# Transformer block: two attention branches, gated mixing and routed expert feed-forward

A Trainium2 kernel in Tile, and a series of changes to it. Each change is traced through the code, then its result is given.

The kernel computes one block for 256 tokens: normalised projections, twelve attention units, gated mixing with an output projection, and a routed expert layer whose results are scattered into the `acc` banks. `line` lists weight pieces that `load()`, `hi()`, `lo()` and `go()` advance: a DMA, a high part on ScalarE, a low part on VectorE, and one matmul half per row tile on TensorE. `bg` and `bg2` hold closures, and each `spot()` pops one from the front, from `bg` first, so small steps run between matmul halves. Tiles of one tag share `bufs` slots, PSUM tags rotate through `bank`, and tile dependencies order the engines. Experts run in pairs: each pair's rows are added into `acc` by `scatter`, and the residual held as `xH` and `xL` is added into the same banks.

## The inputs

The reference program's inputs, by name, type and shape:

~~~text
x: float32 [1, 256, 1024]
norm_mix_g: float32 [1, 1024]
w_in: float32 [1, 1024, 4896]
b_forget: float32 [1, 8]
fox_q_g: float32 [1, 64]
fox_k_g: float32 [1, 64]
nsa_q_g: float32 [1, 64]
nsa_k_g: float32 [1, 64]
cmp_k_w1: float32 [1, 2048, 256]
cmp_k_w2: float32 [1, 256, 64]
cmp_k_pos: float32 [1, 32, 64]
cmp_v_w1: float32 [1, 2048, 256]
cmp_v_w2: float32 [1, 256, 64]
cmp_v_pos: float32 [1, 32, 64]
w_fox_up: float32 [1, 512, 1024]
w_nsa_up: float32 [1, 512, 1024]
w_out: float32 [1, 1024, 1024]
norm_ffn_g: float32 [1, 1024]
w_group: float32 [1, 1024, 4]
b_group: float32 [1, 4]
w_router: float32 [1, 1024, 16]
b_router: float32 [1, 16]
w_gate: float32 [1, 16, 1024, 512]
w_up: float32 [1, 16, 1024, 512]
w_down: float32 [1, 16, 512, 1024]
~~~

## The kernel

This version passes the check below. Parts that the changes do not touch are left out, as marked.

~~~python
from contextlib import ExitStack
import concourse.bass as bass
import concourse.tile as tile
from concourse import mybir
from concourse.masks import make_identity
from concourse._compat import with_exitstack
F32 = mybir.dt.float32
F32R = mybir.dt.float32r
BF16 = mybir.dt.bfloat16
I32 = mybir.dt.int32
AF = mybir.ActivationFunctionType
ALU = mybir.AluOpType
AX = mybir.AxisListType
PSUM = bass.MemoryType.PSUM
EPS = 1e-6
BIG = 1e30
S = 256
D = 1024
DI = 4896
NS = (5, 8, 2, 1, 1, 1)
FINE = 4
LATE = 3, 10, 11
CAP = FULL = 64
C_FQ, C_FK, C_FV, C_FF, C_NQ, C_KC, C_KW, C_GA, C_GB = 0, 512, 1024, 1536, 1544, 2056, 2568, 2848, 3872
@with_exitstack
def block_kernel(ctx, tc, a, out, dbg=None):
    nc = tc.nc
    V, A, G, T = nc.vector, nc.scalar, nc.gpsimd, nc.tensor
    stages = [ctx.enter_context(ExitStack()) for _ in range(7)]
    keep = ctx.enter_context(tc.tile_pool(name="keep", bufs=1))
    ps = ctx.enter_context(tc.tile_pool(name="ps", bufs=1, space=PSUM))
    names = {"o": ["o0"], "tp": ["tp0", "tp1"], "s": ["s0", "s1"], "z": ["z0", "z1", "z2"]}
    mws = [ctx.enter_context(tc.tile_pool(name="mw0", bufs=1, side="right"))]
    act = stages[0].enter_context(tc.tile_pool(name="act", bufs=1, reuse_waits="tile"))
    wp = stages[0].enter_context(tc.tile_pool(name="wp", bufs=1, reuse_waits="tile"))
    wp1 = stages[4].enter_context(tc.tile_pool(name="wp1", bufs=1, reuse_waits="tile"))
    wraw = [stages[i].enter_context(tc.tile_pool(name=f"wraw{i}", bufs=1, reuse_waits="tile")) for i in (3, 5)]
    act0 = stages[6].enter_context(tc.tile_pool(name="act0", bufs=1, reuse_waits="tile"))
    late = stages[2].enter_context(tc.tile_pool(name="late", bufs=1, reuse_waits="tile"))
    at = stages[1].enter_context(tc.tile_pool(name="at", bufs=1, reuse_waits="tile"))
    wk = stages[1].enter_context(tc.tile_pool(name="wk", bufs=2, reuse_waits="tile"))
    def bank(shape, kind, dt=F32):
        tag = names[kind].pop(0)
        names[kind].append(tag)
        return ps.tile(shape, dt, name=tag, tag=tag)
    def bcast(ap, n):
        return bass.AP(tensor=ap.tensor, offset=ap.offset, ap=[[0, 128], [1, n]])
    x_all = keep.tile([128, 2, D], F32, name="x", tag="x")
    x_sb = [x_all[:, t] for t in range(2)]
    gmr = at.tile([16, 128], F32, name="gmr")
    ident = keep.tile([128, 128], F32, name="ident")
    dist = at.tile([128, 256], F32, name="dist")
    w_in = a["w_in"][0].rearrange("(k p) n -> p k n", p=128)
    gT = keep.tile([128, 16], F32, name="gT")
# ... lines 55 to 60 left out
    def add_slots(pool, n):
        for _ in range(n):
            slots_.append((pool, f"m{len(slots_)}"))
    def load_expert(i):
        pr, m, c, e = i // 12, i // 4 % 3, i // 2 % 2, i % 2
        j, fine = i - sum(l < i for l in LATE), False
        if i in LATE:
            w = (wk, rt, lw)[LATE.index(i)].tile([128, 4, 512], F32, name="wl", tag=("gh", "yy", "wl")[LATE.index(i)])
        else:
            pool, tag = slots_[j % len(slots_)]
            fine = 0 <= j - len(slots_) < FINE
            w = first[j - len(slots_)] if fine else pool.tile([128, 4, 512], F32, name=tag, tag=tag)
            if j < FINE:
                first.append(w)
        src = a[("w_gate", "w_up", "w_down")[m]][0, 2 * pr + e].rearrange("(k p) n -> p k n", p=128)
        src = src[:, c * 4:c * 4 + 4] if m < 2 else src[:, :, c * 512:c * 512 + 512]
        if i >= 90:
            rest.append((w, src))
            parts = () if e == 0 else ((0, 2), (2, 4)) if i < 95 else ((0, 2), (2, 3), (3, 4))
            for k0, k1 in parts:
                for w_, src_ in rest:
                    nc.sync.dma_start(out=w_[:, k0:k1], in_=src_[:, k0:k1])
            if e == 1:
                rest.clear()
        else:
            for k0, k1 in ((0, 2), (2, 4)) if fine else ((0, 4),):
                nc.sync.dma_start(out=w[:, k0:k1], in_=src[:, k0:k1])
        tiles.setdefault((2 * pr + e, m), {})[c] = w
    def rsqrt(y, v, n, nm):
        u = at.tile([128, 32], F32, name="rs_u", bufs=2)
        P = v.shape[0]
        V.tensor_scalar(y.bitcast(I32), v.bitcast(I32), -0.5, float(0x5f3759df), op0=ALU.mult, op1=ALU.add)
        for _ in range(3):
            V.scalar_tensor_tensor(u[:P, :n], y, -0.5, y, op0=ALU.mult, op1=ALU.mult)
            V.tensor_tensor(u[:P, :n], u[:P, :n], v, op=ALU.mult)
            V.scalar_tensor_tensor(y, u[:P, :n], 1.5, y, op0=ALU.add, op1=ALU.mult)
    def rms_ops(r):
# ... lines 98 to 100 left out
        return [lambda: V.tensor_scalar(y.bitcast(I32), v.bitcast(I32), -0.5, float(0x5f3759df), op0=ALU.mult, op1=ALU.add),
                lambda: (nw[0](), V.tensor_scalar(v4, v, 0.25, None, op0=ALU.mult)), ny,
                lambda: (nw[1](), V.tensor_scalar(v16, v, 0.0625, None, op0=ALU.mult)), ny, nw[2], ny]
    def split(Ht, Lt, src, eng=None):
        A.activation(Ht, src, AF.Copy)
        (eng or V).tensor_tensor(Lt, src, Ht.bitcast(F32), op=ALU.subtract)
    npc = {"wH": 1, "wL": 1, "raw": -1}
    def piece_of(kind):
        npc[kind] += 1
        i = npc[kind] % 3
        return (wp, wp1, wp)[i].tile([128, 2, 512], F32R, name=kind, tag=f"{kind}{i}")
    def raw_of():
        npc["raw"] += 1
        return wraw[1 - npc["raw"] // 2 % 2].tile([128, 2, 512], F32, name="raw", bufs=2)
    line = []
    done_ = {"load": 0, "hi": 0, "lo": 0, "half": 0}
    def next_of(what):
        i = done_[what]
        done_[what] += 1
        return line[i] if i < len(line) else None
    def load(n=1):
        for _ in range(n):
            P = next_of("load")
            if P:
                P["raw"] = raw_of()
                nc.sync.dma_start(out=P["raw"], in_=P["ap"])
    def hi():
        P = next_of("hi")
        if P:
            P["H"] = piece_of("wH")
            A.activation(P["H"], P["raw"], AF.Copy)
    def lo(eng=None):
        P = next_of("lo")
        if P:
            P["L"] = piece_of("wL")
            (eng or V).tensor_tensor(P["L"], P["raw"], P["H"].bitcast(F32), op=ALU.subtract)
    def go():
        i = done_["half"]
        done_["half"] += 1
        if i < 2 * len(line):
            P = line[i // 2]
            P["mm"](i % 2, P)
    def row_chunk(ap, K, lH, lL, done):
        p = []
        def mm(k0):
            def f(t, P):
                if k0 == 0:
                    p.append(bank([128, 512], "z"))
                ts = slice(t * 128, t * 128 + 128)
                for k in (k0, k0 + 1):
                    T.matmul(p[t], lH[k // 4][:, k % 4, ts], P["H"][:, k - k0], start=(k == 0), stop=False)
                    T.matmul(p[t], lH[k // 4][:, k % 4, ts], P["L"][:, k - k0], start=False, stop=False)
                    T.matmul(p[t], lL[k // 4][:, k % 4, ts], P["H"][:, k - k0], start=False, stop=(k == K - 1))
                if k0 == K - 2:
                    done(t, p[t])
            return f
        for k0 in range(0, K, 2):
            line.append({"ap": ap[:, k0:k0 + 2], "mm": mm(k0)})
    hH = [pool.tile([128, 4, S], F32R, name="hH", tag="hH") for pool in (act0, act)]
    hL = [pool.tile([128, 4, S], F32R, name="hL", tag="hL") for pool in (act0, act)]
    st = at.tile([128, 2, 5], F32, name="st")
    rstd = at.tile([128, 2], F32, name="rstd")
    nrstd = at.tile([128, 2], F32, name="nrstd")
    spare = [mws[0].tile([128, 2, D], F32, name=f"m{i}", tag=f"m{i}") for i in range(5)]
    cdup = spare[0][:, 1].rearrange("p (t a e d) -> p t a e d", t=2, a=4, e=2)
    kraw = at.tile([128, 2, 2, 2, 64], F32, name="kraw")
    kss = at.tile([128, 2, 2, 2], F32, name="kss")
    v_s = at.tile([128, 2, 128], F32, name="v_s")
    v_w = at.tile([128, 2, 128], F32, name="v_w")
    warmer = keep.tile([128, 256], BF16, name="warmer")
    cold = bank([128, 512], "z")
    with tc.manual_schedule():
# ... lines 173 to 175 left out
        WA = []
# ... lines 177 to 191 left out
        dcmp = at.tile([128, 2, 16], F32, name="dcmp")
        G.iota(dcmp, pattern=[[128, 2], [-16, 16]], base=-31, channel_multiplier=1, allow_small_or_imprecise_dtypes=True)
        selv = at.tile([128, 8], F32, name="selv")
        for i in range(4):
            G.iota(selv[32 * i:32 * i + 32], pattern=[[-3, 8]], base=0, channel_multiplier=1, allow_small_or_imprecise_dtypes=True)
        hm = at.tile([128, 8], F32, name="hm")
        G.iota(hm, pattern=[[-16, 8]], base=0, channel_multiplier=1, allow_small_or_imprecise_dtypes=True)
        slot = keep.tile([128, CAP], F32, name="slot")
        G.iota(slot, pattern=[[1, CAP]], base=-1000, channel_multiplier=0, allow_small_or_imprecise_dtypes=True)
        pmc = at.tile([128, 128], F32, name="pmc")
        G.iota(pmc, pattern=[[1, 128]], base=0, channel_multiplier=-1, allow_small_or_imprecise_dtypes=True)
        small = at.tile([36, 128], F32, name="small")
# ... lines 204 to 207 left out
        bfo = at.tile([128, 8], F32, name="bfo")
        nc.sync.dma_start(out=bfo, in_=bcast(a["b_forget"], 8))
        w2 = at.tile([128, 2, 2, 64], F32, name="w2")
        for i, nm in enumerate(("cmp_k_w2", "cmp_v_w2")):
            nc.sync.dma_start(out=w2[:, i], in_=a[nm][0].rearrange("(c p) d -> p c d", p=128))
        wr = keep.tile([128, 8, 20], F32, name="wr")
        nc.sync.dma_start(out=wr[:, :, 0:4], in_=a["w_group"][0].rearrange("(k p) n -> p k n", p=128))
        nc.sync.dma_start(out=wr[:, :, 4:20], in_=a["w_router"][0].rearrange("(k p) n -> p k n", p=128))
        brt = keep.tile([128, 20], F32, name="brt")
# ... lines 217 to 221 left out
        def heat(n):
            for i in range(n):
                T.matmul(cold[:, 0:256], warmer[:, 0:128], warmer, start=True, stop=True, skip_group_check=True)
# ... lines 225 to 229 left out
        def flip(k):
            hp[k] = bank([128, 256], ("tp", "s")[k % 2])
            for t in range(2):
                T.transpose(hp[k][:, t * 128:t * 128 + 128], x_sb[t][:, k * 128:(k + 1) * 128], ident)
        pA = [bank([128, 512], "z") for t in range(2)]
        def norm(src, k, ts):
            A.activation(hH[k // 4][:, k % 4, ts], src, AF.Copy, scale=g_mix[:, k:k + 1])
            V.scalar_tensor_tensor(hL[k // 4][:, k % 4, ts], src, g_mix[:, k:k + 1], hH[k // 4][:, k % 4, ts].bitcast(F32), op0=ALU.mult, op1=ALU.subtract)
# ... lines 238 to 243 left out
        LA = [piece_of("wL")]
# ... lines 245 to 266 left out
        def steps(n):
            for f in rms[:n]:
                f()
            del rms[:n]
# ... lines 271 to 300 left out
    identb = keep.tile([128, 128], BF16, name="identb")
    V.tensor_copy(identb, ident)
    cmask = at.tile([128, 256], F32, name="cmask")
    V.tensor_scalar(cmask, dist, 0.0, BIG, op0=ALU.is_lt, op1=ALU.mult)
    tri = at.tile([128, 128], F32, name="tri")
    V.tensor_scalar(tri, dist[:, 128:256], 0.0, None, op0=ALU.is_le)
    ones = at.tile([128, 128], F32, name="ones")
    V.memset(ones, 1.0)
    alibi = at.tile([128, 8, 256], BF16, name="alibi")
    far = wk.tile([128, 256], F32, name="far", tag="ob")
# ... lines 311 to 313 left out
    mcmp = at.tile([128, 2, 16], F32, name="mcmp")
    V.tensor_scalar(mcmp, dcmp, 0.0, BIG, op0=ALU.is_lt, op1=ALU.mult)
    alic = at.tile([128, 2, 8, 16], F32, name="alic")
    for h in range(8):
        V.scalar_tensor_tensor(alic[:, :, h], dcmp, 2.0 ** -(h + 1), mcmp, op0=ALU.mult, op1=ALU.max)
    anyv = at.tile([128, 2], F32, name="anyv")
    V.tensor_scalar(anyv, dcmp[:, :, 0], 0.0, None, op0=ALU.is_ge)
    selt = at.tile([128, 8], F32, name="selt")
    V.tensor_scalar(selt, selv, 2.5, None, op0=ALU.is_lt)
    V.tensor_scalar(selv, selv, -0.5, None, op0=ALU.is_gt)
    sel = at.tile([128, 2, 8], BF16, name="sel")
# ... lines 325 to 328 left out
    hmt = at.tile([128, 8], F32, name="hmt")
# ... lines 330 to 334 left out
    before = keep.tile([128, 128], BF16, name="before")
# ... lines 336 to 338 left out
    half = keep.tile([128, 2, 3], F32, name="half")
# ... lines 340 to 342 left out
    smT = at.tile([128, 36], F32, name="smT")
# ... lines 344 to 347 left out
    gq = at.tile([128, 2], F32, name="gq")
# ... lines 349 to 351 left out
    hrstd = at.tile([128, 2], F32, name="hrstd")
    V.tensor_scalar(hrstd, rstd, 0.5, None, op0=ALU.mult)
    ngate = at.tile([128, 2, 24], F32, name="ngate")
    ffr = at.tile([128, 2, 8], F32, name="ffr")
    ng = ngate.rearrange("p t (h b) -> p t h b", b=3)
    nqT = at.tile([128, 4, S], F32, name="nqT")
    fqT = at.tile([128, 4, S], F32, name="fqT", tag="e3")
    fkT = at.tile([128, 4, S], F32, name="fkT", tag="e2")
    v_f = at.tile([128, 2, 512], F32, name="v_f")
    tg = [late.tile([128, 2, D], F32, name=f"tg{i}") for i in range(2)]
    oA = [late.tile([128, 4, S], F32R, name=f"oA{i}") for i in range(2)]
    oB = [late.tile([128, 4, S], F32R, name=f"oB{i}") for i in range(2)]
    kSW = at.tile([128, 2, 2, 256], F32, name="kSW")
    order = [i for i in range(96) if i not in LATE]
    bg = []
    bg2 = []
    def spot(n=1):
        for _ in range(n):
            if bg or bg2:
                (bg or bg2).pop(0)()
    def qk_heads(qT, gain):
        st_ = {}
        def squares(t):
            st_["sq"] = wk.tile([128, 8, 64], F32, name="sqq", bufs=1)
            A.activation(st_["sq"], st_["raw"][t], AF.Square)
        def sums(t):
            V.tensor_reduce(st_["ss"][:, t], st_["sq"], axis=AX.X, op=ALU.add)
        def roots():
            ssf = st_["ss"].rearrange("p t h -> p (t h)")
            V.tensor_scalar(ssf, ssf, 1.0 / 64, EPS, op0=ALU.mult, op1=ALU.add)
            st_["rs"] = wk.tile([128, 2, 8], F32, name="qrs")
            rsqrt(st_["rs"].rearrange("p t h -> p (t h)"), ssf, 16, "q")
        def scaled(t):
            V.tensor_tensor(st_["raw"][t], st_["raw"][t], st_["rs"][:, t, :, None].to_broadcast([128, 8, 64]), op=ALU.mult)
        def turned(t):
            p = bank([128, 4, 128], "tp")
            for j in range(4):
                T.transpose(p[:, j], st_["raw"][t][:, 2 * j:2 * j + 2].rearrange("p a d -> p (a d)"), ident)
            A.activation(qT[:, :, t * 128:t * 128 + 128], p, AF.Copy, scale=gain)
        def done(t, p):
            if t == 0:
                st_["raw"] = [wk.tile([128, 8, 64], F32, name="qraw", bufs=3) for _ in range(2)]
                st_["ss"] = wk.tile([128, 16], F32, name="qss").rearrange("p (t h) -> p t h", t=2)
            A.activation(st_["raw"][t], p.rearrange("p (h d) -> p h d", h=8), AF.Copy, scale=rstd[:, t:t + 1])
            if t == 0:
                bg.append(lambda: squares(0))
            else:
                bg.extend([lambda: (sums(0), squares(1)), nothing, lambda: (sums(1), roots()), lambda: (scaled(0), scaled(1)), nothing,
                           lambda: turned(0), lambda: turned(1)])
        return done
    def nothing():
        pass
    def gate_done(i, hf):
        def done(t, p):
            A.activation(tg[i][:, t, 512 * hf:512 * hf + 512], p, AF.Tanh, scale=hrstd[:, t:t + 1])
        return done
    def fv_done(t, p):
        A.activation(v_f[:, t], p, AF.Copy, scale=rstd[:, t:t + 1])
    def up_done(i, hf):
        def done(t, p):
            c = slice(512 * hf, 512 * hf + 512)
            m = tg[i][:, t, c]
            V.scalar_tensor_tensor(m, m, 1.0, p, op0=ALU.add, op1=ALU.mult)
            if i == 0:
                V.tensor_tensor(m, m, tg[1][:, t, c], op=ALU.add)
                bg.extend([nothing, nothing, lambda: mix_turn(hf, t)])
        return done
    def mix_turn(hf, t):
        p = bank([128, 4, 128], "tp")
        for j in range(4):
            T.transpose(p[:, j], tg[0][:, t, 512 * hf + 128 * j:512 * hf + 128 * j + 128], ident)
        ts = slice(t * 128, t * 128 + 128)
        split(mixH[hf][:, :, ts], mixL[hf][:, :, ts], p)
    def nsa_unit(pr, b):
        g, vb = pr // 2, (v_s, v_w)[b]
# ... lines 427 to 434 left out
    def fox_unit(pr):
        def scores(ps_):
            for t, c in ((0, slice(0, 128)), (1, slice(128, 384))):
                n, ts = 128 * (t + 1), slice(t * 128, t * 128 + 128)
                rs_ = [(i, slice(64 * i, 64 * i + 64), 2 * pr + i) for i in (1, 0)]
                for i, r, h in rs_:
                    T.matmul(ps_[i][:, c], sel[r, 0, h:h + 1].to_broadcast([64, 128]), pbf[r, 0:n], start=True, stop=False)
                    T.matmul(ps_[i][:, c], pbf[r, ts], sel[r, 1, h:h + 1].to_broadcast([64, n]), start=False, stop=False)
                for i, r, h in rs_:
                    T.matmul(ps_[i][:, c], fqT[r, pr, ts], fkT[r, pr, 0:n], start=False, stop=True)
        return dict(scores=scores, more=[[cmask[:, 128:256], cmask]] * 2, gate=None,
                    vs=[[v_f[:, k, (2 * pr + i) * 64:(2 * pr + i) * 64 + 64] for k in range(2)] for i in range(2)], first=True, cmp=None, out=oA, pr=pr)
    cols = (slice(0, 128), slice(128, 384))
    obank = [None]
    def u_scores(u):
        ps_ = [bank([128, 512], "s") for i in range(2)]
        u["scores"](ps_)
        u["mx"] = wk.tile([128, 2, 2], F32, name="mx", bufs=4)
        u["sm"] = wk.tile([128, 2, 2], F32, name="sm", bufs=4)
        u["sc"] = [wk.tile([128, 384], F32, name="sc", bufs=4) for i in range(2)]
# ... lines 455 to 457 left out
    def u_exps(u):
        for t in range(2):
            for i in (1, 0):
                sc = u["sc"][i][:, cols[t]]
                A.activation(sc, sc, AF.Exp, scale=-1.0, bias=u["mx"][:, i, t:t + 1], accum_out=u["sm"][:, i, t:t + 1])
    def u_norm(u):
        V.reciprocal(u["sm"], u["sm"])
        if u["gate"] is not None:
            V.tensor_tensor(u["sm"], u["sm"], u["gate"], op=ALU.mult)
        for i in range(2):
            for t in range(2):
                sc = u["sc"][i][:, cols[t]]
                V.tensor_scalar(sc, sc, u["sm"][:, i, t:t + 1], None, op0=ALU.mult)
    def u_turn(u):
        u["PT"] = []
        for i in range(2):
# ... lines 474 to 476 left out
            PT = wk.tile([128, 384], F32, name="PT", bufs=4)
            A.activation(PT, p, AF.Copy)
            u["PT"].append(PT)
    def u_av(u):
        if u["first"]:
            obank[0] = bank([128, 256], "o")
        o, last = obank[0], u["out"] is not None
        u["o"] = o
        for k, c, cs in ((0, slice(0, 256), slice(0, 256)), (1, slice(256, 384), slice(128, 256))):
            for i in (1, 0):
                T.matmul(o[64 * i:64 * i + 64, cs], u["vs"][i][k], u["PT"][i][:, c], start=(u["first"] and k == 0),
                         stop=(last and k == 1 and u["cmp"] is None), tile_position=(0, 64 * i), skip_group_check=True)
    def u_out(u):
        if u["out"] is None:
            return
        o = u["o"]
        if u["cmp"] is not None:
            T.matmul(o, vblk[:, 2 * u["pr"]:2 * u["pr"] + 2].rearrange("p a d -> p (a d)"), pcT, start=False, stop=True, skip_group_check=True)
        u["ob"] = wk.tile([128, S], F32, name="ob")
        A.activation(u["ob"], o, AF.Copy)
    def u_parts(u):
        if u["out"] is not None:
            split(u["out"][0][:, u["pr"]], u["out"][1][:, u["pr"]], u["ob"])
    for c0, done in ((C_NQ, qk_heads(nqT, gq_nsa)), (C_FQ, qk_heads(fqT, gq_fox)), (C_GA, gate_done(0, 0)), (C_FK, qk_heads(fkT, gk_fox)),
                     (C_FV, fv_done), (C_GA + 512, gate_done(0, 1)), (C_GB, gate_done(1, 0)), (C_GB + 512, gate_done(1, 1))):
        row_chunk(w_in[:, :, c0:c0 + 512], 8, hH, hL, done)
    for i, nm, oX in ((1, "w_nsa_up", oB), (0, "w_fox_up", oA)):
        for hf in range(2):
            wu = a[nm][0].rearrange("(k p) n -> p k n", p=128)
            row_chunk(wu[:, :, 512 * hf:512 * hf + 512], 4, oX[0:1], oX[1:2], up_done(i, hf))
    wo = a["w_out"][0].rearrange("(k p) n -> p k n", p=128)
    WO = {}
    for i, c in ((0, 0), (1, 0), (0, 1), (1, 1), (2, 0), (3, 0), (2, 1), (3, 1)):
        WO[i, c] = {"ap": wo[:, 2 * i:2 * i + 2, 512 * c:512 * c + 512]}
        line.append(WO[i, c])
    w1 = [a[nm][0].rearrange("(h j p) f -> p j h f", p=128, h=2) for nm in ("cmp_k_w1", "cmp_v_w1")]
    w1t = {}
    def load_w1(j):
        w1t[j] = []
        for kv in range(2):
            r = spare[(4, 1)[j // 2 % 2]][:, kv].rearrange("p (h j f) -> p h j f", h=2, j=2)
            for hf in range(2):
                nc.sync.dma_start(out=r[:, hf], in_=w1[kv][:, j:j + 2, hf])
            w1t[j].append(r)
    with tc.manual_schedule():
        load(2)
        load_w1(0)
        load(2)
        load_w1(2)
        pB = [bank([128, 512], "z") for t in range(2)]
        WB = []
        def splitB(i):
            Ht, Lt = piece_of("wH"), piece_of("wL")
            split(Ht[:, :, :288], Lt[:, :, :288], rawB[i // 2][:, i % 2 * 2:i % 2 * 2 + 2])
            WB.append((Ht, Lt))
        def mmB(i):
            for t in range(2):
                for k in (2 * i, 2 * i + 1):
                    Hk, Lk = (w[:, k % 2, :288] for w in WB[i])
                    ts = slice(t * 128, t * 128 + 128)
                    T.matmul(pB[t][:, :288], hH[k // 4][:, k % 4, ts], Hk, start=(k == 0), stop=False)
                    T.matmul(pB[t][:, :288], hH[k // 4][:, k % 4, ts], Lk, start=False, stop=False)
                    T.matmul(pB[t][:, :288], hL[k // 4][:, k % 4, ts], Hk, start=False, stop=(k == 7))
        cT = spare[2][:, 0].rearrange("p (a k) -> p a k", a=4)
        blkT = spare[3][:, 0].rearrange("p (v j g n) -> p v j g n", v=2, j=16, g=2)
# ... lines 542 to 544 left out
        krs = at.tile([128, 8], F32, name="krs")
        sqk = wk.tile([128, 8, 64], F32, name="sqq", bufs=1)
# ... lines 547 to 552 left out
        def blocks(kv):
            for e in range(2):
                r = slice(64 * e, 64 * e + 64)
                src = cT[r, 2 * kv, :]
                src = bass.AP(tensor=src.tensor, offset=src.offset + e, ap=[src.ap[0], [256, 2], [16, 15], [2, 16]])
                dst = blkT[r, kv, :, :, 0:15].rearrange("p j g n -> p g n j")
                V.tensor_tensor(dst, src, posT[r, kv][:, None, None, :].to_broadcast([64, 2, 15, 16]), op=ALU.add)
        ph = bank([128, 512], "o")
        def mlp(j):
            for jj in range(2):
                for kv in (1, 0):
                    for hf in range(2):
                        o = 64 * hf + 32 * kv
                        T.matmul(ph[o:o + 32, 0:256], blkT[:, kv, hf * 8 + j + jj].rearrange("p g n -> p (g n)"), w1t[j][kv][:, hf, jj],
                                 start=(j + jj == 0), stop=(j + jj == 7), tile_position=(0, o), skip_group_check=True)
        for i in range(3):
            splitB(i)
# ... lines 570 to 572 left out
        pc = [cdup_turn(i) for i in range(2)]
        hi()
        mmB(2)
        for i in range(2):
            A.activation(cT[:, 2 * i:2 * i + 2], pc[i], AF.Copy)
        hi()
        lo()
        V.memset(blkT[:, :, :, :, 15:16], 0.0)
        mmB(3)
        blocks(0)
        for t in range(2):
            p, rs1 = pB[t], rstd[:, t:t + 1]
            A.activation(kraw[:, 1, t], p[:, 0:128].rearrange("p (g d) -> p g d", g=2), AF.Copy, scale=rs1)
            A.activation(v_w[:, t], p[:, 128:256], AF.Copy, scale=rs1)
            A.activation(ngate[:, t], p[:, 256:280], AF.Exp, scale=nrstd[:, t:t + 1])
            V.scalar_tensor_tensor(ffr[:, t], p[:, 280:288], rs1, bfo, op0=ALU.mult, op1=ALU.add)
        hi()
        lo()
        fe = wk.tile([128, 16], F32, name="fe", bufs=1)
        gjunk = wk.tile([128, 1], F32, name="gjunk", bufs=1)
        fu = wk.tile([128, 16], F32, name="fu", bufs=1)
        fl = at.tile([128, 16], F32, name="fl")
        ff2 = ffr.rearrange("p t h -> p (t h)")
        V.scalar_tensor_tensor(fe, ff2, -1.0, ff2, op0=ALU.mult, op1=ALU.min)
        def kk_turn(b):
            p = bank([128, 2, 2, 128], "tp")
            for t in range(2):
                for g in range(2):
                    T.transpose(p[:, g, t], kdup[:, b * 4 + t * 2 + g].rearrange("p a d -> p (a d)"), ident)
            A.activation(kSW[:, b], p.rearrange("p g t k -> p g (t k)"), AF.Copy, scale=gk_nsa)
        def half_a(*fs):
            go()
            lo()
            load()
            for f in fs:
                f()
        def half_b(*fs):
            go()
            hi()
            for f in fs:
                f()
        def k_sums():
            V.tensor_reduce(kssf, sqk, axis=AX.X, op=ALU.add)
            V.tensor_scalar(kssf, kssf, 1.0 / 64, EPS, op0=ALU.mult, op1=ALU.add)
        def k_scaled():
            for i in range(2):
                V.tensor_tensor(kdup[:, :, i], krf, krs[:, :, None].to_broadcast([128, 8, 64]), op=ALU.mult)
        def f_table():
            V.tensor_scalar(fu, fe, 1.0, None, op0=ALU.add)
            A.activation(fl, fu, AF.Ln)
            A.activation(gjunk, fl[:, 0:1], AF.Exp)
        def gates_():
            V.tensor_scalar(ngate, ngate, 1.0, None, op0=ALU.add)
            V.reciprocal(ngate, ngate)
        half_a(lambda: blocks(1))
        half_b(lambda: A.activation(sqk, krf, AF.Square), lambda: A.activation(fe, fe, AF.Exp))
        half_a(k_sums)
        half_b(lambda: rsqrt(krs, kssf, 8, "k"), f_table)
        mlp(0)
        half_a(k_scaled)
        mlp(2)
        load_w1(4)
        load_w1(6)
        half_b(gates_)
        kk_turn(0)
        half_a(spot)
        kk_turn(1)
        half_b(spot)
        mlp(4)
        half_a(spot, spot)
        mlp(6)
        hb = wk.tile([64, 256], F32, name="hb", tag="PT", bufs=4)
        A.activation(hb, ph[64:128, 0:256], AF.Copy)
        hs = wk.tile([64, 256], F32, name="hs", tag="PT", bufs=4)
        ge = wk.tile([64, 256], F32, name="ge", tag="PT", bufs=4)
        def gelu():
            V.tensor_tensor(hs, ph[0:64, 0:256], hb, op=ALU.add)
            V.tensor_tensor(ge, hs, hs, op=ALU.mult)
            V.tensor_scalar(ge, ge, 0.044715, 1.0, op0=ALU.mult, op1=ALU.add)
            V.tensor_tensor(ge, ge, hs, op=ALU.mult)
        half_b(spot)
        half_a(spot, gelu)
        go()
        spot(2)
        hi()
        A.activation(ge, ge, AF.Tanh, scale=0.7978845608028654)
        half_a(lambda: V.scalar_tensor_tensor(ge, ge, 1.0, hs, op0=ALU.add, op1=ALU.mult))
        half_b()
        hT = wk.tile([128, 2, 64], F32, name="hT", bufs=1)
        hTv = at.tile([128, 2, 2, 4, 16], F32, name="hTv")
        pw = {}
        def g_turn():
            p = bank([128, 512], "tp")
            for f in range(2):
                T.transpose(p[:, f * 64:f * 64 + 64], ge[:, f * 128:f * 128 + 128], ident[:64, :64])
            V.tensor_scalar(hT, p[:, 0:128].rearrange("p (f c) -> p f c", f=2), 0.5, None, op0=ALU.mult)
            V.tensor_copy(hTv, hT[:, :, 32:64].rearrange("p f (g n) -> p f g n", g=2)[:, :, :, None, :].to_broadcast([128, 2, 2, 4, 16]))
# ... lines 670 to 676 left out
        vblk = at.tile([128, 8, 64], F32, name="vblk", tag="kraw")
        kcst = wk.tile([32, 2], F32, name="kcst", bufs=1)
        kcn = wk.tile([32, 2, 64], F32, name="kcn", bufs=1)
        kcT = at.tile([128, 32], F32, name="kcT")
        scT = wk.tile([128, 2, 256], F32, name="sqq", bufs=1)
        s_c = at.tile([128, 2, 8, 16], F32, name="s_c", tag="hTv")
        scf = s_c.rearrange("p t h n -> p (t h) n")
        mc = wk.tile([128, 16], F32, name="mc", bufs=1)
        pcT = at.tile([128, S], F32, name="pcT", tag="dist")
        cum = wk.tile([128, 2, 8], F32, name="cum", bufs=1)
        cpart = at.tile([128, 2, 2, 64], BF16, name="cpart")
        pbf = at.tile([128, S], BF16, name="pbf")
        ks_ = wk.tile([32, 64], F32, name="kcs", bufs=1)
# ... lines 690 to 694 left out
        def c_turn():
            p = bank([128, 512], "tp")
            T.transpose(p[:, 0:32], kcn.rearrange("p a d -> p (a d)"), ident[:32, :32])
            V.tensor_scalar(kcT, p[:, 0:32], gk_nsa, None, op0=ALU.mult)
# ... lines 699 to 713 left out
        def c_exp():
            V.tensor_reduce(mc, scf, axis=AX.X, op=ALU.min)
            V.tensor_tensor(scf, scf, mc[:, :, None].to_broadcast([128, 16, 16]), op=ALU.subtract)
            A.activation(scf, scf, AF.Exp, scale=-1.0)
# ... lines 718 to 729 left out
        def f_log():
            V.scalar_tensor_tensor(fu, fu, -1.0, fe, op0=ALU.add, op1=ALU.subtract)
            V.tensor_tensor(fu, fl, fu, op=ALU.subtract)
            V.scalar_tensor_tensor(fl, ff2, 0.0, fu, op0=ALU.min, op1=ALU.subtract)
# ... lines 734 to 747 left out
        def f_turn():
# ... lines 749 to 751 left out
            V.tensor_copy(pbf, pb.rearrange("p t k -> p (t k)"))
        bg[:] = [g_turn, c_in, c_root, nothing, c_turn, c_scores, c_bias, c_exp, c_norm, nothing, c_out] + bg
        bg2.extend([f_log, f_sum, nothing, f_turn])
        EARLY = 0
        add_slots(mws[0], NS[0])
        units = [nsa_unit(pr, b) for pr in range(4) for b in range(2)] + [fox_unit(pr) for pr in range(4)]
        for n in range(len(units) + 1):
# ... lines 759 to 765 left out
            if u:
                u_scores(u)
            go()
            if u:
                u_exps(u)
            spot()
            lo()
            load()
            go()
            spot()
            if w and w["cmp"] is not None:
                u_parts(w)
            hi()
            if v:
                u_av(v)
            if n == 3:
                spot()
            if u:
                go()
                u_norm(u)
            if v and v["cmp"] is None:
                u_out(v)
                u_parts(v)
            if n > 2 and bg2:
                bg2.pop(0)()
            spot()
            if 3 <= n < 3 + NS[0]:
                load_expert(order[EARLY])
                EARLY += 1
            if u:
                lo()
                load()
                go()
                spot()
                hi()
        assert len(bg) < 3 and not bg2, (len(bg), len(bg2))
        stages[1].close()
        mws.append(ctx.enter_context(tc.tile_pool(name="mw1", bufs=1, side="right", reuse_waits="tile")))
        add_slots(mws[1], NS[1])
        mixH = [pool.tile([128, 4, S], F32R, name="mixH", tag="hH") for pool in (act0, act)]
        mixL = [pool.tile([128, 4, S], F32R, name="mixL", tag="hL") for pool in (act0, act)]
        for i in range(8):
            go()
            lo()
            load()
            spot()
            go()
            hi()
            spot()
            if i < NS[1]:
                load_expert(order[EARLY])
# ... lines 817 to 819 left out
    root = late.tile([128, 1], F32, name="root")
# ... lines 821 to 823 left out
    mws.append(ctx.enter_context(tc.tile_pool(name="mw2", bufs=1, side="right", reuse_waits="tile")))
    add_slots(mws[2], NS[2])
    rt = ctx.enter_context(tc.tile_pool(name="rt", bufs=1, side="right", reuse_waits="tile"))
    xm = x_sb
    def small_(shape, nm, dt=F32):
        return rt.tile(shape, dt, name=nm)
    xTt = rt.tile([128, 2, 8, 128], F32, name="xT", tag="yy")
    xT = [xTt[:, t] for t in range(2)]
    xH = [rt.tile([128, D], F32R, name="xH0")]
    xL = [rt.tile([128, D], F32R, name="xL0")]
# ... lines 834 to 843 left out
    def onehot(d, t, e0, n):
        V.tensor_tensor(d[:, t].rearrange("p (e c) -> p e c", e=n), slot[:, None, :].to_broadcast([128, n, CAP]),
                        rank[t][:, e0:e0 + n, None].to_broadcast([128, n, CAP]), op=ALU.is_equal)
    def route_ops(t):
        l5, b = lg[:, t].rearrange("p (g e) -> p g e", e=4), beat[:, t]
        bf = b.rearrange("p g i j -> p g (i j)")
        def block(i, j, op):
            S2 = [128, 5, 2, 2]
            return lambda: V.tensor_tensor(b[:, :, i:i + 2, j:j + 2], l5[:, :, None, j:j + 2].to_broadcast(S2),
                                           l5[:, :, i:i + 2, None].to_broadcast(S2), op=op)
        def pairs(i, j, op):
            o = 4 * i + j
            return lambda: V.tensor_tensor(bf[:, :, o:o + 11:10], l5[:, :, j::2], l5[:, :, i::2], op=op)
        return [lambda: V.scalar_tensor_tensor(lg[:, t], ros[t][:, 0:20], rs[:, t, 1:2], brt, op0=ALU.mult, op1=ALU.add),
                block(2, 0, ALU.is_ge), pairs(1, 0, ALU.is_ge), block(0, 2, ALU.is_gt), pairs(0, 1, ALU.is_gt),
                lambda: V.tensor_reduce(cnt[:, t], b.rearrange("p g i j -> p (g i) j"), axis=AX.X, op=ALU.add),
                lambda: V.tensor_scalar(ohg[:, t], cnt[:, t, 0:4], 0.5, None, op0=ALU.is_lt),
                lambda: V.scalar_tensor_tensor(Cm[:, t], cnt[:, t, 4:20].rearrange("p (g e) -> p g e", e=4), 1.5,
                                               ohg[:, t, :, None].to_broadcast([128, 4, 4]), op0=ALU.is_lt, op1=ALU.mult)]
    def flip4(t, c):
        p = bank([128, 4, 128], "tp")
        for j in range(4):
            T.transpose(p[:, j], xm[t][:, (4 * c + j) * 128:(4 * c + j) * 128 + 128], ident)
        return p
    def flip2(i):
        p = bank([128, 2, 128], "tp")
        for j in range(2):
            T.transpose(p[:, j], xm[1][:, (2 * i + j) * 128:(2 * i + j) * 128 + 128], ident)
        A.activation(xT[1][:, 2 * i:2 * i + 2], p, AF.Copy)
    def logits(t, k0, k1):
        for k in range(k0, k1):
            T.matmul(ros[t][:, 0:20], xT[t][:, k], wr[:, k], start=(k == 0), stop=(k == 7))
    def square(t, c0, c1, i):
        A.activation(junk[:, c0 % 512:c0 % 512 + c1 - c0], xm[t][:, c0:c1], AF.Square, accum_out=ssq[:, t, i:i + 1])
    py = [bank([128, 512], "s") for t in range(2)]
    pz = [bank([128, 512], "z") for i in range(3)]
    def zpart(t, c0, c1):
        return pz[0][:, c0:c1] if t == 0 else pz[1 + c0 // 256][:, c0 % 256:c0 % 256 + c1 - c0]
    def evac(t, c0, c1):
        src = zpart(t, c0 - 512, c1 - 512) if c0 >= 512 else py[t]
        V.scalar_tensor_tensor(xm[t][:, c0:c1], src, 0.5, x_sb[t][:, c0:c1], op0=ALU.mult, op1=ALU.add)
    def more_slots(i, *ended):
        for j in ended:
            stages[j].close()
        mws.append(ctx.enter_context(tc.tile_pool(name=f"mw{i}", bufs=1, side="right", reuse_waits="tile")))
        add_slots(mws[i], NS[i])
    def mm(i, c, t, c0=0, c1=512):
        if c and t == 1 and c1 - c0 > 256:
            return mm(i, c, t, 0, 256), mm(i, c, t, 256, 512)
        for k in (2 * i, 2 * i + 1):
            Hk, Lk = (WO[i, c][w][:, k % 2, c0:c1] for w in "HL")
            ts = slice(t * 128, t * 128 + 128)
            o = zpart(t, c0, c1) if c else py[t]
            T.matmul(o, mixH[k // 4][:, k % 4, ts], Hk, start=(k == 0), stop=False, skip_group_check=True)
            T.matmul(o, mixH[k // 4][:, k % 4, ts], Lk, start=False, stop=False, skip_group_check=True)
            T.matmul(o, mixL[k // 4][:, k % 4, ts], Hk, start=False, stop=(k == 7), skip_group_check=True)
    for i, c in ((0, 0), (1, 0), (0, 1), (1, 1)):
        for t in range(2):
            mm(i, c, t)
            spot()
        lo()
        load()
        hi()
    more_slots(3, 6)
    for i in (2, 3):
        for t in range(2):
            mm(i, 0, t)
        lo()
        hi()
    for t in range(2):
        evac(t, 0, 512)
    ros = [bank([128, 40], nm) for nm in ("o", "s")]
    rank = [r[:, 20:36] for r in ros]
    junk = bank([128, 512], "s")
    names["s"].reverse()
# ... lines 919 to 921 left out
    lw = lw_.enter_context(tc.tile_pool(name="lw", bufs=1, side="right", reuse_waits="tile"))
# ... lines 923 to 926 left out
    for t in range(2):
        square(t, 0, 512, 0)
    A.activation(xH[0][:, 0:512], xm[0][:, 0:512], AF.Copy)
    V.tensor_tensor(xL[0][:, 0:512], xm[0][:, 0:512], xH[0][:, 0:512].bitcast(F32), op=ALU.subtract)
    mm(2, 1, 0)
    mm(3, 1, 0)
# ... lines 933 to 953 left out
    with tc.manual_schedule():
# ... lines 955 to 961 left out
        def run(*fs):
            for f in fs:
                f()
# ... lines 965 to 971 left out
        def keep_warm(n):
            for i in range(n):
                T.matmul(warm[:, 0:256], identb, warmer, start=True, stop=True, skip_group_check=True)
# ... lines 975 to 981 left out
        act = ctx.enter_context(tc.tile_pool(name="act2", bufs=1, reuse_waits="tile"))
        wk = ctx.enter_context(tc.tile_pool(name="wk2", bufs=1, reuse_waits="tile"))
# ... lines 984 to 986 left out
        xH.append(act.tile([128, D], F32R, name="xH1"))
        xL.append(act.tile([128, D], F32R, name="xL1"))
# ... lines 989 to 993 left out
        Sr = wk.tile([128, 2, 4 * CAP], F32R, name="one4")
# ... lines 995 to 999 left out
        xg = wk.tile([128, 8, 256], F32, name="xg")
# ... lines 1001 to 1008 left out
        def rank1():
            T.matmul(ros[1][:, 20:36], oneb, Cb[:, 0], start=True, stop=False)
            T.matmul(ros[1][:, 20:36], before, Cb[:, 1], start=False, stop=True)
# ... lines 1012 to 1018 left out
        def gate0(k):
            for i in range(2):
                T.matmul(pg0[64 * i:64 * i + 64], xg[:, k, 64 * i:64 * i + 64], tiles[i, 0][k // 4][:, k % 4], start=(k == 0), stop=(k == 7),
                         tile_position=(0, 64 * i))
# ... lines 1023 to 1085 left out
    def gather(q):
        xg = wk.tile([128, 8, 256], F32, name="xg")
        Sr = (wk, wk1[0])[q % 2].tile([128, 2, 4 * CAP], F32R, name="one4")
# ... lines 1089 to 1098 left out
    def slots(pr, Sb):
# ... lines 1100 to 1103 left out
        c = wk.tile([128, 3], F32, name="csl")
        j6 = wk.tile([128, 6], F32, name="j6")
# ... lines 1106 to 1109 left out
    def rows(Sb):
# ... lines 1111 to 1113 left out
        ST = wk1[0].tile([128, 2, 128], F32R, name="ST", bufs=3)
        V.tensor_copy(ST, pt)
        return ST
    def proj(w0, w1, xg, o, between=()):
# ... lines 1118 to 1125 left out
        return p
    def scatter(yHL, ST, c0, n, first=False, stop=False):
        for t in range(2):
            q = acc[t][c0 // 512][:, c0 % 512:c0 % 512 + n]
            T.matmul(q, ST[:, t], yHL[:, 0, c0:c0 + n], start=first, stop=False, skip_group_check=True)
            T.matmul(q, ST[:, t], yHL[:, 1, c0:c0 + n], start=False, stop=stop, skip_group_check=True)
    def parts(yHL, p, c0, n):
        A.activation(yHL[:, 0, c0:c0 + n], p[:, 0:n], AF.Copy)
        V.tensor_tensor(yHL[:, 1, c0:c0 + n], p[:, 0:n], yHL[:, 0, c0:c0 + n].bitcast(F32), op=ALU.subtract)
    xgs, wk1 = {0: xg}, []
    gh = wk.tile([128, 4, 512], F32, name="gh", tag="gh")
    sg, hid, hdT = gh[:, 0], gh[:, 1], gh[:, 2].rearrange("p (f c) -> p f c", f=4)
    def down(pr, f, p, c0, n=512, both=(0, 1)):
        for i in both:
            T.matmul(p[64 * i:64 * i + 64, 0:n], hdT[:, f, 64 * i:64 * i + 64], tiles[2 * pr + i, 2][c0 // 512][:, f, c0 % 512:c0 % 512 + n],
                     start=(f == 0), stop=(f == 3), tile_position=(0, 64 * i))
    def ready(pr):
        Sb = wk.tile([128, 2, 2 * CAP], BF16, name="one2")
        for t in range(2):
            onehot(Sb, t, 2 * pr, 2)
        def rest_():
            c = slots(pr, Sb)
            return c, Sb, rows(Sb) if pr else None
        return rest_
    def expert_pair(pr, pend):
        xg, o = xgs[pr // 2], pr % 2 * 128
        if pr:
            pg = proj(tiles[2 * pr, 0], tiles[2 * pr + 1, 0], xg, o, pre0)
            pre0.clear()
            c, Sb, ST = pre.pop()
            A.activation(sg, pg, AF.Silu, scale=c[:, 1:2])
        pu = proj(tiles[2 * pr, 1], tiles[2 * pr + 1, 1], xg, o, [lambda: pre.append(ready(pr + (pr > 0))())])
        if pr == 0:
            c, Sb, ST = pre.pop()
            A.activation(sg, pg0, AF.Silu, scale=c[:, 1:2])
        V.scalar_tensor_tensor(hid, sg, c[:, 2:3], pu, op0=ALU.mult, op1=ALU.mult)
        if pr == 1:
            pend = pend[0], pend[1][0]
        if pend:
            scatter(*pend, 0, 512, pr == 1)
        if pend and pr % 2 == 1:
            scatter(*pend, 512, 512, pr == 1)
        p = bank([128, 4, 128], "tp")
        for f in range(4):
            T.transpose(p[:, f], hid[:, f * 128:f * 128 + 128], ident)
        A.activation(hdT, p, AF.Copy)
        if pend and pr % 2 == 0:
# ... lines 1173 to 1175 left out
        y = rt.tile([128, 2, D], F32R, name="y", tag="yy")
# ... lines 1177 to 1182 left out
            if nxt[0] < 96 - len(LATE):
                load_expert(order[nxt[0]])
                nxt[0] += 1
        if pr in (2, 4):
            for t in (pr // 4,):
                for hf in range(2):
                    for X in (xH, xL):
                        V.tensor_tensor(acc[t][hf], acc[t][hf], X[t][:, hf * 512:hf * 512 + 512].bitcast(F32), op=ALU.add)
        if pr == 0:
            lw_.close()
            wk1.append(ctx.enter_context(tc.tile_pool(name="wk3", bufs=1, side="right", reuse_waits="tile")))
            got = []
            pre0.extend([lambda: got.append(rows(Sb)), lambda: pre.append(ready(1)())])
            return y, got
        return y, ST
    def last_pair(pend):
        xg, o = xgs[3], 128
        c, Sb, ST = pre.pop()
        pg = proj(tiles[14, 0], tiles[15, 0], xg, o, [lambda c0=c0: scatter(*pend, c0, 512) for c0 in (0, 512)])
        A.activation(sg, pg, AF.Silu, scale=c[:, 1:2])
        pu = [bank([128, 512], nm) for nm in ("z", "tp")]
        def up(k0, k1, h):
# ... lines 1205 to 1222 left out
        y = rt.tile([128, 2, D], F32R, name="y", tag="yy")
# ... lines 1224 to 1265 left out
    res = pool.tile([128, 2, D], F32, name="res", tag=tag)
# ... lines 1267 to 1269 left out
    with tc.If(n_most > FULL):
        xg = wk.tile([128, 8, 256], F32, name="xg")
        for t in range(2):
            xo = rt.tile([128, D], F32, name="sqx", tag="yy")
# ... lines 1274 to 1283 left out
        with tc.For_i(0, 16, 1) as e:
            ws3 = []
            for m, nm in enumerate(("w_gate", "w_up", "w_down")):
                src = a[nm][0][bass.ds(e, 1)].rearrange("o (k p) n -> p (o k) n", p=128)
                hs_ = []
                for c in range(2):
                    pool, tag = slots_[2 * m + c]
                    w = pool.tile([128, 4, 512], F32, name=tag, tag=tag)
# ... lines 1292 to 1294 left out
            ce = wk.tile([128, 2], F32, name="ce")
# ... lines 1296 to 1316 left out
_INS = ["x", "norm_mix_g", "w_in", "b_forget", "fox_q_g", "fox_k_g", "nsa_q_g", "nsa_k_g", "cmp_k_w1", "cmp_k_w2", "cmp_k_pos",
        "cmp_v_w1", "cmp_v_w2", "cmp_v_pos", "w_fox_up", "w_nsa_up", "w_out", "norm_ffn_g", "w_group", "b_group", "w_router",
        "b_router", "w_gate", "w_up", "w_down"]
def kernel(**inputs):
# ... lines 1321 to 1325 left out
    for name in _INS:
        arr = np.ascontiguousarray(inputs[name])
        arrays[f"in_{name}"] = arr
        args[name] = nc.dram_tensor(f"in_{name}", arr.shape, mybir.dt.from_np(arr.dtype), kind="ExternalInput").ap()
    out = nc.dram_tensor("out", (1, S, D), F32, kind="ExternalOutput").ap()
# ... lines 1331 to 1335 left out
~~~

## The check

Each version is built for the chip and then run in the instruction-level simulator with its race detector on. The run must end, and the outputs must be finite and agree with the reference within bounds. A version can fail by a data race (a PSUM bank conflict among them), a semaphore race, a deadlock, NaN or inf, wrong values, a read of memory that it has not written, or a refusal by the build. The simulator fills memory that was never written with NaN and refuses most reads of bytes that still belong to an earlier tile. Tile gives a tile its slot at its first write; tiles of one tag take their slots in the order in which the code first writes them, while other ready work may be reordered; a deadlock over slots is found when the kernel is built.

## Change 1, to the kernel above

~~~diff
--- before.py
+++ after.py
@@ -390,7 +390,7 @@
             A.activation(qT[:, :, t * 128:t * 128 + 128], p, AF.Copy, scale=gain)
         def done(t, p):
             if t == 0:
-                st_["raw"] = [wk.tile([128, 8, 64], F32, name="qraw", bufs=3) for _ in range(2)]
+                st_["raw"] = [wk.tile([128, 8, 64], F32, name="qraw", bufs=2) for _ in range(2)]
                 st_["ss"] = wk.tile([128, 16], F32, name="qss").rearrange("p (t h) -> p t h", t=2)
             A.activation(st_["raw"][t], p.rearrange("p (h d) -> p h d", h=8), AF.Copy, scale=rstd[:, t:t + 1])
             if t == 0:
@@ -414,7 +414,7 @@
             V.scalar_tensor_tensor(m, m, 1.0, p, op0=ALU.add, op1=ALU.mult)
             if i == 0:
                 V.tensor_tensor(m, m, tg[1][:, t, c], op=ALU.add)
-                bg.extend([nothing, nothing, lambda: mix_turn(hf, t)])
+                bg.extend([nothing, lambda: mix_turn(hf, t)])
         return done
     def mix_turn(hf, t):
         p = bank([128, 4, 128], "tp")
@@ -1183,8 +1183,8 @@
             if nxt[0] < 96 - len(LATE):
                 load_expert(order[nxt[0]])
                 nxt[0] += 1
-        if pr in (2, 4):
-            for t in (pr // 4,):
+        if pr == 1:
+            for t in range(2):
                 for hf in range(2):
                     for X in (xH, xL):
                         V.tensor_tensor(acc[t][hf], acc[t][hf], X[t][:, hf * 512:hf * 512 + 512].bitcast(F32), op=ALU.add)
~~~

The change cuts qraw from three slots to two, queues one nothing instead of two before mix_turn, and moves the residual adds of xH and xL into acc to pair 1 for both row tiles. Two things are to be checked: whether every queued read of one head group's qraw tiles is issued before the next group's done writes those slots, and whether each acc bank has been started before its adds.

A group queues eight closures, `turned(0)` and `turned(1)` last. nqT's are popped by the eight spots before `bg[:] =` sets eleven entries ahead of fqT's eight. Iterations 0 to 3 pop 4 + 4 + 4 + 5 = 17, so at n = 4 half 30 runs fkT's `done(0)`, spot() pops `turned(0)`, half 31 runs `done(1)`, and spot() pops `turned(1)`. Both writes precede the reads in code, but on ScalarE, while the reads are TensorE transposes. The two turns take the two `tp` tags and half 31 reuses half 30's weight piece, so no transpose needs an activation behind a waiting write; each slot comes back.

With one `nothing`, the eight-trip loop leaves `nothing` and `mix_turn(1, 1)`; two spots beside `mm` clear them before `mixH[1]` is read.

At pair 1 both scatters pass `pr == 1` as `first`, starting all four `acc` banks ahead of the adds. VectorE writes leave `has_written` set (the Trainium skill, "PSUM — Partial Sum Buffer"), so later scatters add on top.

Verdict: it passes the check.

Result: the version passed the check.

## Change 2, on top of change 1

~~~diff
--- before.py
+++ after.py
@@ -390,7 +390,7 @@
             A.activation(qT[:, :, t * 128:t * 128 + 128], p, AF.Copy, scale=gain)
         def done(t, p):
             if t == 0:
-                st_["raw"] = [wk.tile([128, 8, 64], F32, name="qraw", bufs=2) for _ in range(2)]
+                st_["raw"] = [wk.tile([128, 8, 64], F32, name="qraw", bufs=3) for _ in range(2)]
                 st_["ss"] = wk.tile([128, 16], F32, name="qss").rearrange("p (t h) -> p t h", t=2)
             A.activation(st_["raw"][t], p.rearrange("p (h d) -> p h d", h=8), AF.Copy, scale=rstd[:, t:t + 1])
             if t == 0:
@@ -506,7 +506,7 @@
             row_chunk(wu[:, :, 512 * hf:512 * hf + 512], 4, oX[0:1], oX[1:2], up_done(i, hf))
     wo = a["w_out"][0].rearrange("(k p) n -> p k n", p=128)
     WO = {}
-    for i, c in ((0, 0), (1, 0), (0, 1), (1, 1), (2, 0), (3, 0), (2, 1), (3, 1)):
+    for i, c in ((0, 0), (1, 0), (0, 1), (1, 1)):
         WO[i, c] = {"ap": wo[:, 2 * i:2 * i + 2, 512 * c:512 * c + 512]}
         line.append(WO[i, c])
     w1 = [a[nm][0].rearrange("(h j p) f -> p j h f", p=128, h=2) for nm in ("cmp_k_w1", "cmp_v_w1")]
@@ -579,15 +579,15 @@
         lo()
         V.memset(blkT[:, :, :, :, 15:16], 0.0)
         mmB(3)
+        hi()
         blocks(0)
+        lo()
         for t in range(2):
             p, rs1 = pB[t], rstd[:, t:t + 1]
             A.activation(kraw[:, 1, t], p[:, 0:128].rearrange("p (g d) -> p g d", g=2), AF.Copy, scale=rs1)
             A.activation(v_w[:, t], p[:, 128:256], AF.Copy, scale=rs1)
             A.activation(ngate[:, t], p[:, 256:280], AF.Exp, scale=nrstd[:, t:t + 1])
             V.scalar_tensor_tensor(ffr[:, t], p[:, 280:288], rs1, bfo, op0=ALU.mult, op1=ALU.add)
-        hi()
-        lo()
         fe = wk.tile([128, 16], F32, name="fe", bufs=1)
         gjunk = wk.tile([128, 1], F32, name="gjunk", bufs=1)
         fu = wk.tile([128, 16], F32, name="fu", bufs=1)
@@ -627,12 +627,12 @@
         half_a(lambda: blocks(1))
         half_b(lambda: A.activation(sqk, krf, AF.Square), lambda: A.activation(fe, fe, AF.Exp))
         half_a(k_sums)
+        mlp(0)
         half_b(lambda: rsqrt(krs, kssf, 8, "k"), f_table)
-        mlp(0)
-        half_a(k_scaled)
         mlp(2)
         load_w1(4)
         load_w1(6)
+        half_a(k_scaled)
         half_b(gates_)
         kk_turn(0)
         half_a(spot)
@@ -650,14 +650,10 @@
             V.tensor_tensor(ge, hs, hs, op=ALU.mult)
             V.tensor_scalar(ge, ge, 0.044715, 1.0, op0=ALU.mult, op1=ALU.add)
             V.tensor_tensor(ge, ge, hs, op=ALU.mult)
-        half_b(spot)
-        half_a(spot, gelu)
-        go()
-        spot(2)
-        hi()
-        A.activation(ge, ge, AF.Tanh, scale=0.7978845608028654)
-        half_a(lambda: V.scalar_tensor_tensor(ge, ge, 1.0, hs, op0=ALU.add, op1=ALU.mult))
-        half_b()
+            A.activation(ge, ge, AF.Tanh, scale=0.7978845608028654)
+        half_b(spot, gelu)
+        half_a(spot)
+        half_b(spot, spot, lambda: V.scalar_tensor_tensor(ge, ge, 1.0, hs, op0=ALU.add, op1=ALU.mult))
         hT = wk.tile([128, 2, 64], F32, name="hT", bufs=1)
         hTv = at.tile([128, 2, 2, 4, 16], F32, name="hTv")
         pw = {}
@@ -778,10 +774,8 @@
             hi()
             if v:
                 u_av(v)
-            if n == 3:
-                spot()
+            go()
             if u:
-                go()
                 u_norm(u)
             if v and v["cmp"] is None:
                 u_out(v)
@@ -789,15 +783,14 @@
             if n > 2 and bg2:
                 bg2.pop(0)()
             spot()
+            lo()
+            load()
             if 3 <= n < 3 + NS[0]:
                 load_expert(order[EARLY])
                 EARLY += 1
-            if u:
-                lo()
-                load()
-                go()
-                spot()
-                hi()
+            go()
+            spot()
+            hi()
         assert len(bg) < 3 and not bg2, (len(bg), len(bg2))
         stages[1].close()
         mws.append(ctx.enter_context(tc.tile_pool(name="mw1", bufs=1, side="right", reuse_waits="tile")))
@@ -887,6 +880,13 @@
             stages[j].close()
         mws.append(ctx.enter_context(tc.tile_pool(name=f"mw{i}", bufs=1, side="right", reuse_waits="tile")))
         add_slots(mws[i], NS[i])
+    def piece(i, c):
+        r = raw_of()
+        nc.sync.dma_start(out=r, in_=wo[:, 2 * i:2 * i + 2, 512 * c:512 * c + 512])
+        Ht = piece_of("wH")
+        Lt = piece_of("wL")
+        split(Ht, Lt, r)
+        WO[i, c] = {"H": Ht, "L": Lt}
     def mm(i, c, t, c0=0, c1=512):
         if c and t == 1 and c1 - c0 > 256:
             return mm(i, c, t, 0, 256), mm(i, c, t, 256, 512)
@@ -902,16 +902,16 @@
             mm(i, c, t)
             spot()
         lo()
-        load()
         hi()
     more_slots(3, 6)
     for i in (2, 3):
+        piece(i, 0)
         for t in range(2):
             mm(i, 0, t)
-        lo()
-        hi()
     for t in range(2):
         evac(t, 0, 512)
+    for i in (2, 3):
+        piece(i, 1)
     ros = [bank([128, 40], nm) for nm in ("o", "s")]
     rank = [r[:, 20:36] for r in ros]
     junk = bank([128, 512], "s")
@@ -1163,6 +1163,13 @@
             pend = pend[0], pend[1][0]
         if pend:
             scatter(*pend, 0, 512, pr == 1)
+        if pr == 4:
+            identr = wk1[0].tile([128, 128], F32R, name="identr")
+            A.activation(identr, ident, AF.Copy)
+            for t in range(2):
+                for hf in range(2):
+                    for X in (xH, xL):
+                        T.matmul(acc[t][hf], identr, X[t][:, hf * 512:hf * 512 + 512], start=False, stop=False, skip_group_check=True)
         if pend and pr % 2 == 1:
             scatter(*pend, 512, 512, pr == 1)
         p = bank([128, 4, 128], "tp")
@@ -1183,11 +1190,6 @@
             if nxt[0] < 96 - len(LATE):
                 load_expert(order[nxt[0]])
                 nxt[0] += 1
-        if pr == 1:
-            for t in range(2):
-                for hf in range(2):
-                    for X in (xH, xL):
-                        V.tensor_tensor(acc[t][hf], acc[t][hf], X[t][:, hf * 512:hf * 512 + 512].bitcast(F32), op=ALU.add)
         if pr == 0:
             lw_.close()
             wk1.append(ctx.enter_context(tc.tile_pool(name="wk3", bufs=1, side="right", reuse_waits="tile")))
~~~

The change restores three qraw slots, reorders the projection calls, loads the last four w_out pieces through piece(), and adds the residual at pair 4 by identr matmuls. Two things are to be checked: whether each go() follows the hi(), lo() and oA/oB writes it reads, and whether the identr matmuls with start=False accumulate onto acc sums already begun in every bank.

The printed calls before the unit loop make nine `hi()`, eight `lo()` and twelve `go()`. Iteration n issues halves 12+4n to 15+4n, which read pieces 6+2n and 7+2n; on entry H exists through piece 8+2n and L through 7+2n, and each iteration adds two of each. A new H takes the tag of the piece three back, whose last half is the `go()` just issued. Thirteen iterations end at half 63; `oB` is first read by half 64 and `oA` by half 72, past every `u_parts`. `piece(i, 0)` and `piece(i, 1)` split their weights ahead of the `mm` calls that read them.

At pair 1 `scatter` is called for columns 0 and 512 with `first` true, so the high-part matmul of each of the four `acc` banks sets its bits over 512 columns. Pair 4 comes later. Eight `identr` matmuls, one per row tile, half and part, find set bits and accumulate (the Trainium skill, "PSUM — Partial Sum Buffer"); the vector adds are gone, so the residual enters once.

Verdict: it passes the check.

Result: the version passed the check.

## Change 3, on top of change 2

~~~diff
--- before.py
+++ after.py
@@ -390,7 +390,7 @@
             A.activation(qT[:, :, t * 128:t * 128 + 128], p, AF.Copy, scale=gain)
         def done(t, p):
             if t == 0:
-                st_["raw"] = [wk.tile([128, 8, 64], F32, name="qraw", bufs=3) for _ in range(2)]
+                st_["raw"] = [wk.tile([128, 8, 64], F32, name="qraw", bufs=2) for _ in range(2)]
                 st_["ss"] = wk.tile([128, 16], F32, name="qss").rearrange("p (t h) -> p t h", t=2)
             A.activation(st_["raw"][t], p.rearrange("p (h d) -> p h d", h=8), AF.Copy, scale=rstd[:, t:t + 1])
             if t == 0:
@@ -900,7 +900,6 @@
     for i, c in ((0, 0), (1, 0), (0, 1), (1, 1)):
         for t in range(2):
             mm(i, c, t)
-            spot()
         lo()
         hi()
     more_slots(3, 6)
~~~

The change cuts qraw from three slots to two and removes the spot() after each mm() in the first output-projection loop. Two things are to be checked: whether fqT's turned closures are issued before fkT's done writes their qraw slots, and whether every mix_turn queued in bg has been run before mm() reads the columns of mixH and mixL that it writes.

Entries 18 and 19 of `bg` are fqT's `turned(0)` and `turned(1)`; four spots per iteration issue them before the third and the fourth `go()` of n = 4, halves 30 and 31, where fkT's `done` writes. That place holds.

`up_done` queues `nothing` and one `mix_turn` at halves 74, 75, 78 and 79, in trips 5 and 7 of the eight-trip loop. Two spots per trip pop six of the eight entries in trips 5 to 7: `mix_turn(0, 0)`, `(0, 1)` and `(1, 0)`, each behind a `nothing`. `nothing` and `mix_turn(1, 1)` stay queued, and the deleted spots stood between them and the next reads.

`mm` for i = 0 and 1 reads `mixH[0]`, which is complete. `mm(2, 0, 0)` reads columns 0:128 of `mixH[1]`, which `mix_turn(1, 0)` wrote. `mm(2, 0, 1)` reads columns 128:256, which only `mix_turn(1, 1)` writes. `mixH[1]` took the `hH` slot at its first write, so these bytes still belong to `hH[1]`: the read is refused, and a chip would multiply stale activations.

Verdict: it reads memory that it has not written, or goes out of bounds.

Result: the version read memory that it had not written, or went out of bounds.

~~~text
RuntimeError: Attempt to read data for sbuf tensor mixH_2008 (id: 325) accessed memory that's potentially conflicting with
  - hH_97 (line 159, id: 12)
~~~

## Change 4, on top of change 1

~~~diff
--- before.py
+++ after.py
@@ -414,7 +414,7 @@
             V.scalar_tensor_tensor(m, m, 1.0, p, op0=ALU.add, op1=ALU.mult)
             if i == 0:
                 V.tensor_tensor(m, m, tg[1][:, t, c], op=ALU.add)
-                bg.extend([nothing, lambda: mix_turn(hf, t)])
+                bg.extend([nothing, nothing, lambda: mix_turn(hf, t)])
         return done
     def mix_turn(hf, t):
         p = bank([128, 4, 128], "tp")
@@ -778,7 +778,7 @@
             hi()
             if v:
                 u_av(v)
-            if n == 3:
+            if n < 4:
                 spot()
             if u:
                 go()
~~~

The change queues two nothing entries instead of one before each mix_turn, and calls the additional spot() in the unit loop for n below 4 instead of only at 3. Two things are to be checked: whether each closure popped from bg or bg2 follows the writes of the tiles it reads, and whether every mix_turn runs before mm() reads its columns of mixH and mixL.

Five spots per iteration for n below 4 pop twenty times. `bg` holds eleven entries and fqT's eight, queued by halves 14 and 15 in n = 0; fqT's first, entry 12, is popped in n = 2. At n = 3 the spots take `scaled`, a `nothing`, `turned(0)`, `turned(1)` and then `f_sum`, behind `f_log` from `bg2.pop(0)()`. Both lists are popped from the front, so queue order is kept, and f_log's `fe`, `fu` and `fl` date from halves 1 and 3. fkT's `done` writes come at n = 4, after both turns; its own eight are popped in n = 4 and 5, before the fox units at n = 8.

Four `mix_turn` entries, each behind two `nothing`, make twelve. Trips 5 to 7 of the eight-trip loop pop six, including `mix_turn(0, 0)` and `(0, 1)`, the whole of `mixH[0]` that i = 0 and 1 read. The eight spots beside `mm` pop the other six before `mm(2, 0, 0)` first reads `mixH[1]`.

Verdict: it passes the check.

Result: the version passed the check.
